# A change to a kernel

A Trainium2 kernel in raw Bass. Each change is traced through the code before it is run; then its result is given, and at the end why.

## The inputs

From the reference program:

~~~python
D_MODEL = 1024
BATCH = 1
SEQ = 1024
DEPTH = 1
DEC_BATCH = 1
DEC_SEQ = 64
PAST_LEN = 128
CHUNK = 64
HEAD_DIM = 64
MIX_WIDTH = D_MODEL
W_A = MIX_WIDTH // 2
W_B = MIX_WIDTH - W_A
H_A = W_A // HEAD_DIM
H_B = W_B // HEAD_DIM
N_PREV_CHUNKS = 8
BAND_CHUNKS = N_PREV_CHUNKS + 1
BAND_PAST = N_PREV_CHUNKS * CHUNK
REL_CLIP = 128
N_REL = 2 * REL_CLIP + 1
Q_BLOCK = 128
N_GROUPS = 4
EXPERTS_PER_GROUP = 8
N_EXPERTS = N_GROUPS * EXPERTS_PER_GROUP
TOP_K_IN_GROUP = 2
D_EXPERT = D_MODEL // 4
IN_COLS = 3 * W_A + H_A + 3 * W_B
SPLITS = (W_A, 2 * W_A, 3 * W_A, 3 * W_A + H_A, 3 * W_A + H_A + W_B, 3 * W_A + H_A + 2 * W_B)
N_MOD = 6
RMS_EPS = 1e-6
ATTN_SCALE = HEAD_DIM ** -0.5
FORGET_BIAS_INIT = 3.0
kernel_name = 'hymba_fox_chunkband_hmoe_stream_step'
~~~

The reference program's inputs, by name, type and shape:

~~~text
x_prompt: float32 [1, 1024, 1024]
x_sample: float32 [1, 64, 1024]
cache_k_a: float32 [1, 1, 128, 8, 64]
cache_v_a: float32 [1, 1, 128, 8, 64]
cache_logf_a: float32 [1, 1, 128, 8]
cache_k_b: float32 [1, 1, 128, 8, 64]
cache_v_b: float32 [1, 1, 128, 8, 64]
c_prompt: float32 [1, 1024]
c_sample: float32 [1, 1024]
w_ada: float32 [1, 1024, 6144]
b_ada: float32 [1, 6144]
norm_mix: float32 [1, 1024]
norm_ffn: float32 [1, 1024]
w_in: float32 [1, 1024, 3080]
b_fgate: float32 [1, 8]
rel_bias: float32 [1, 8, 257]
onorm_a: float32 [1, 512]
onorm_b: float32 [1, 512]
w_out: float32 [1, 1024, 1024]
w_router_group: float32 [1, 1024, 4]
b_router_group: float32 [1, 4]
w_router_expert: float32 [1, 1024, 32]
b_router_expert: float32 [1, 32]
w_gate: float32 [1, 32, 1024, 256]
w_up: float32 [1, 32, 1024, 256]
w_down: float32 [1, 32, 256, 1024]
norm_final: float32 [1024]
~~~

## The kernel

This version passes the check below. Parts that the changes do not touch are left out, as marked.

~~~python
from contextlib import ExitStack
import concourse.bass as bass
from concourse import mybir
F32 = mybir.dt.float32
F32R = mybir.dt.float32r
I32 = mybir.dt.int32
ALU = mybir.AluOpType
ACT = mybir.ActivationFunctionType
AX = mybir.AxisListType
P = 128
D = 1024
NC = D // P
SEQ, DEC, PAST = 1024, 64, 128
NT = SEQ // P
TOK = SEQ + DEC
HD = 64
PAIRS = 4
UNITS = 2 * (NT + 1)
KEYS = SEQ + PAST + DEC
BAND_TILES = 5
BAND = BAND_TILES * P
# ... lines 22 to 47 stand in the diff
HELD = 4
def rows_of(t):
    return DEC if isinstance(t, int) and t == NT else P
def cond_of(t):
    return 1 if isinstance(t, int) and t == NT else 0
def alone(eng, sem, value, waited):
    eng.wait_ge(sem, value)
    eng.sem_inc(waited, 1)
def ahead(i, j, m):
    return (j + m) % 2, i + (j + m) // 2
def rep(ap, dim, n):
    a = ap.unsqueeze(dim)
    shape = list(a.shape)
    shape[dim] = n
    return a.to_broadcast(shape)
class Scope:
# ... lines 64 to 66 left out
    def sb(self, name, shape, dt=F32):
        return self.ctx.enter_context(self.nc.sbuf_tensor(f"{self.name}_{name}_sb", shape, dt))
    def ps(self, name, shape, dt=F32):
        return self.ctx.enter_context(self.nc.psum_tensor(f"{self.name}_{name}_ps", shape, dt))
    def sem(self, name):
        self.sems.append(self.ctx.enter_context(self.nc.semaphore(f"{self.name}_{name}_sem")))
        return self.sems[-1]
class Own:
    def __init__(self, eng, sem, base=0):
        self.eng, self.sem, self.base, self.n = eng, sem, base, 0
    def __call__(self, ins, wait=True):
        ins.then_inc(self.sem, 1)
        self.n += 1
        if wait:
            self.eng.wait_ge(self.sem, self.base + self.n)
def build(nc, a, o):
    with ExitStack() as ctx:
        keep = Scope(nc, ctx, "keep")
        consts = keep.sb("consts", [P, K_END])
# ... lines 86 to 96 stand in the diff
            yrows=nc.dram_tensor("expert_rows", (2 * TOK, D), F32, kind="Internal").ap(),
        )
        with ExitStack() as attention:
            hT = [attention.enter_context(nc.sbuf_tensor(f"hT_{n}", [P, NC, TOK], F32R)) for n in ("hi", "lo")]
# ... lines 101 to 107 left out
            k["w_ld"], k["w_split"] = w_scope.sem("ld"), w_scope.sem("split")
            for group in ("fox", "band"):
                with ExitStack() as c:
# ... lines 111 to 116 stand in the diff
                experts(nc, Scope(nc, c2, "moe"), a, k)
            with ExitStack() as c2:
                finish(nc, Scope(nc, c2, "fin"), a, o, k, g2)
def modulation_rows(pe, w, sc, out):
    parts = P // GROUP
    for kc in range(NC):
        first = GROUP * (kc % parts)
        ins = pe.matmul(out[first:first + GROUP, :], sc[:, kc, :], w[:, kc, :], start=(kc < parts), stop=(kc >= NC - parts))
    return ins
def modulate_in(nc, s, a, o, k, hT):
    consts, vecs, mod = k["consts"], k["vecs"], k["mod"]
# ... lines 128 to 149 left out
    mod_ps = s.ps("mod", [P, 512])
    f_ps = s.ps("f", [P, 3 * 512])
    mod_rows = [s.sb(f"mod_rows{j}", [P, 512]) for j in range(2)]
    vec_ld, c_ld, wf_ld = s.sem("vec_ld"), s.sem("c_ld"), s.sem("wf_ld")
# ... lines 154 to 159 left out
    xT_ready, xT_out_act, xT_out_dve = s.sem("xT_ready"), s.sem("xT_out_act"), s.sem("xT_out_dve")
# ... lines 161 to 165 left out
    xp, xs = a["x_prompt"][0], a["x_sample"][0]
    block = s.ctx.enter_context(nc.Block())
# ... lines 168 to 174 stand in the diff
            load_half(n)
        sp.dma_start(w_f[:, :, :], a["w_f"]).then_inc(wf_ld, 16)
# ... lines 177 to 215 left out
        def load(t, j):
            r = rows_of(t)
            src = xs if r == DEC else xp[bass.ds(t * P, P), :]
            act.dma_start(x[j][0:r, :], src).then_inc(x_ld[j], 16)
        for t in range(2):
            load(t, t)
        own = Own(act, own_act)
# ... lines 223 to 262 left out
        ident = consts[:, K_ID:K_ID + P]
# ... lines 264 to 315 left out
        own = Own(dve, own_dve)
# ... lines 317 to 358 left out
        one = consts[0:8, K_ONES:K_ONES + 1]
# ... lines 360 to 369 left out
    first = max(0, t - BAND_TILES + 1) if group == "band" else 0
    return [(b * P, P, b) for b in range(first, t + 1)]
def attend(nc, s, group, a, o, k, hT, w):
    fox = group == "fox"
    consts, rows_all, waited = k["consts"], k["rows_all"], k["waited"]
    g = 0 if fox else 1
    ident = consts[:, K_ID:K_ID + P]
    h_hi, h_lo = hT
    most = SEQ if fox else BAND
    kv = s.sb("kv", [P, NT + 1, 2, P])
    cache = s.sb("cache", [P, 2, P])
    twice = s.sb("twice", [P, 2, 2, 2, HD])
    q_both = s.sb("q_both", [P, 2, TOK], F32R)
# ... lines 383 to 389 stand in the diff
    rden = s.sb("rden", [P, UNITS])
    if fox:
        bias = s.sb("forget", [P, 2, KEYS])
        ident_r = s.sb("ident_r", [P, P], F32R)
        causal_r = s.sb("causal_r", [P, P], F32R)
# ... lines 395 to 397 left out
    pT_ps = s.ps("pT", [P, NT, P])
    o_ps = [s.ps(f"o{j}", [P, 512]) for j in range(2)]
    banks = [s_ps[n // 2][:, 512 * (n % 2):512 * (n % 2) + 512] for n in range(4)]
    slot = [t % 4 for t in range(NT)] + [1]
    w_ld, w_split = k["w_ld"], k["w_split"]
    cache_ld, bias_ld = s.sem("cache_ld"), s.sem("bias_ld")
    bias_set = None if fox else s.sem("bias_set")
    rows_ready, kv_out, q_twice, k_twice = s.sem("rows_ready"), s.sem("kv_out"), s.sem("q_twice"), s.sem("k_twice")
    T_ready, hi_done, lo_done = s.sem("T_ready"), s.sem("hi_done"), s.sem("lo_done")
    s_ready, max_done, exp_done = s.sem("s_ready"), s.sem("max_done"), s.sem("exp_done")
# ... lines 408 to 413 stand in the diff
    units = [(ORDER[u // 2], u % 2) for u in range(UNITS)]
    keys = [unit_keys(group, t) for t, _ in units]
    chunks = [[(b, min(b + 4, len(kb))) for b in range(0, len(kb), 4)] for kb in keys]
    chunk0 = [sum(len(c) for c in chunks[:u]) for u in range(UNITS + 1)]
    @block.sync
    def _(sp):
# ... lines 420 to 425 left out
        def store_rows(i):
            t0 = 0 if fox else NT - o["k_b_prompt"].shape[0] // P
            for n, name in enumerate(("k", "v")):
                dst = o[f"{name}_{'a' if fox else 'b'}_prompt"][:, bass.ds(i * P, P)]
                sp.dma_start(dst.rearrange("(t p) n -> p t n", p=P), kv[:, t0:NT, n, :]).then_inc(stored, 16)
                dst = o[f"{name}_{'a' if fox else 'b'}_sample"][:, bass.ds(i * P, P)]
                sp.dma_start(dst, kv[0:DEC, NT, n, :]).then_inc(stored, 16)
        if fox:
            load_w(0)
# ... lines 435 to 442 stand in the diff
                sp.dma_start(cache[:, n, :], a[f"cache_{name}_{'a' if fox else 'b'}"][:, bass.ds(i * P, P)])\
                  .then_inc(cache_ld, 16)
            sp.wait_ge(kv_out, TILES * (i + 1))
# ... lines 446 to 486 left out
    def _(pe):
        with pe.Fori(0, PAIRS) as i:
# ... lines 489 to 535 left out
            def transpose(u):
                (t, h), kb = units[u], keys[u]
                r = rows_of(t)
                alone(pe, exp_done, UNITS * i + u + 1, waited)
                for b0, b1 in chunks[u]:
                    for b in range(b0, b1):
# ... lines 542 to 559 stand in the diff
                r = rows_of(ORDER[at])
                alone(pe, oT_out, TILES * i + at + 1, waited)
                pe.transpose(o_ps[at % 2][0:r, P:2 * P], oT[:, 0:r], ident).then_inc(back_ready, 1)
# ... lines 563 to 573 left out
            for u in range(UNITS):
                if u:
                    alone(pe, pT_out, chunk0[UNITS] * i + chunk0[u], waited)
# ... lines 577 to 587 stand in the diff
        if fox:
            for m in range(2):
                kc = slice(4 * m, 4 * m + 4)
                dve.wait_ge(w_split, 2 * m + 1)
                dve.tensor_tensor(w["lo"][:, kc, :], w["raw"][:, :, :], w["hi"][:, kc, :], ALU.subtract).then_inc(w_split, 1)
        with dve.Fori(0, PAIRS) as i:
# ... lines 594 to 608 left out
            def row_max(u):
                (t, h), kb = units[u], keys[u]
                r, n = rows_of(t), sum(b[1] for b in kb)
                alone(dve, s_ready, UNITS * i + u + 1, waited)
                j0 = kb[0][0] if fox else ((BAND_TILES - 1) * P - PAST if t == NT else BAND - n)
                dve.tensor_tensor_reduce(probs[u % 2][0:r, 0:n], s_ps[u % 2][0:r, 0:n], bias[0:r, h, j0:j0 + n],
                                         -SCALE, BIG, ALU.add, ALU.min, nmax[0:r, u:u + 1]).then_inc(max_done, 1)
# ... lines 616 to 630 stand in the diff
            if not fox:
                dve.tensor_scalar(bias[:, :, :], bias[:, :, :], 1.0 / SCALE, None, ALU.mult).then_inc(bias_set, 1)
                alone(dve, bias_set, i + 1, waited)
                dve.memset(bias[P // 2:P, :, 0:HD], NEG)
                dve.memset(bias[0:P // 2, :, BAND - HD:BAND], NEG).then_inc(masks_set, 1)
# ... lines 636 to 652 left out
    def _(act):
        if fox:
            for m in range(2):
# ... lines 656 to 662 stand in the diff
                act.wait_ge(kv_out, TILES * i + t + 1)
                act.wait_ge(T_ready, TS * i + t)
# ... lines 665 to 667 left out
            def upper(t):
# ... lines 669 to 674 left out
                act.activation(k_hi[:, :, k0:k0 + r], bank[:, 2:4, :], ACT.Copy).then_inc(hi_done, 1)
            def exp(u):
                r, n = rows_of(units[u][0]), sum(b[1] for b in keys[u])
                act.wait_ge(max_done, UNITS * i + u + 1)
                act.activation(probs[u % 2][0:r, 0:n], probs[u % 2][0:r, 0:n], ACT.Exp, bias=nmax[0:r, u:u + 1],
# ... lines 680 to 686 stand in the diff
                r = rows_of(t)
                act.wait_ge(back_ready, TILES * i + at + 1)
                act.wait_ge(rden_done, UNITS * i + 2 * at + 2)
                for h in range(2):
                    ins = act.activation(rows_all[0:r, t, bass.ds(i * P + (512 * g + HD * h), HD)],
                                         o_ps[at % 2][0:r, P + HD * h:P + HD * h + HD], ACT.Copy,
                                         scale=rden[0:r, 2 * at + h:2 * at + h + 1])
# ... lines 694 to 711 left out
def mix_out(nc, s, a, o, k, g2):
    consts, vecs, mod, rows_all, table = k["consts"], k["vecs"], k["mod"], k["rows_all"], k["table"]
    waited = k["waited"]
    ident = consts[:, K_ID:K_ID + P]
    ones = consts[:, K_ONES:K_ONES + P]
# ... lines 717 to 722 stand in the diff
    x = s.sb("x", [P, D])
    osq = s.sb("osq", [P, D])
    hs, hr = s.sb("head_ms", [P, 16]), s.sb("head_rstd", [P, 16])
    on = s.sb("on", [P, D])
# ... lines 727 to 730 left out
    h2 = s.sb("h2", [P, D])
# ... lines 732 to 747 left out
    picked = s.sb("picked", [P, NE])
    before = s.sb("before", [P, NE])
    slot = s.sb("slot", [P, NE])
    junk = s.sb("junk", [P, NE])
    slot_f = s.sb("slot_f", [P, 2])
# ... lines 753 to 765 stand in the diff
    ld, gate_cols, gate_ready, gate_out = s.sem("ld"), s.sem("gate_cols"), s.sem("gate_ready"), s.sem("gate_out")
    half_set, scaled, zeroed = s.sem("half_set"), s.sem("scaled"), s.sem("zeroed")
    osq_done, hms_done, hr_done, on_ready = s.sem("osq_done"), s.sem("hms_done"), s.sem("hr_done"), s.sem("on_ready")
    oT_ready, oT_out, y_ready, y_used = s.sem("oT_ready"), s.sem("oT_out"), s.sem("y_ready"), s.sem("y_used")
    x_ld, x1_done, xsq_done, ms_done, rstd_done = (s.sem(n) for n in ("x_ld", "x1_done", "xsq_done", "ms_done", "rstd_done"))
    scaled_h2, h2_ready, h2_stored = s.sem("scaled_h2"), s.sem("h2_ready"), s.sem("h2_stored")
# ... lines 772 to 777 stand in the diff
    GATES = [(G1, g1), (SH2, sh2), (SC2, a2), (G2, g2)]
    LOOP = range(0, NT - 3)
    def over_steps(eng, step):
# ... lines 781 to 788 left out
    def tile_rows(t, r):
        return rows_all[0:r, bass.ds(t, 1), :].rearrange("p a n -> p (a n)")
    @block.sync
    def _(sp):
# ... lines 793 to 798 stand in the diff
                r = rows_of(t)
                sp.wait_ge(x1_done, t)
                sp.dma_start(x[0:r, :], xs if r == DEC else xp[bass.ds(t * P, P), :]).then_inc(x_ld, 16)
# ... lines 802 to 839 left out
    def _(pe):
        pe.wait_ge(gate_cols, 1)
        for n, (sec, _) in enumerate(GATES):
            for cond in range(2):
                m = 2 * n + cond
                dst = (oT_ps, h2T_ps)[m % 2]
                if m >= 2:
                    pe.wait_ge(gate_out, m - 1)
                for c in range(NC):
                    col = a2col[:, c, cond:cond + 1] if sec == SC2 else mod[:, sec, c, cond:cond + 1]
                    ins = pe.matmul(dst[:, c, :], col.to_broadcast([P, P]), ident, start=True, stop=True)
# ... lines 851 to 857 stand in the diff
            for c in range(NC):
                ins = pe.transpose(oT_ps[:, c, 0:r], on[0:r, c * P:(c + 1) * P], ident[0:r, 0:r])
# ... lines 860 to 881 left out
            ins.then_inc(lg_ready, 1)
        def positions(t):
# ... lines 884 to 890 stand in the diff
                transpose_h(n)
# ... lines 892 to 898 left out
                positions(n)
# ... lines 900 to 905 stand in the diff
            _, dst = GATES[m // 2]
            src = (oT_ps, h2T_ps)[m % 2]
            act.wait_ge(gate_ready, m + 1)
            act.activation(dst[:, m % 2, :], src[:, :, :].rearrange("p c n -> p (c n)"), ACT.Copy).then_inc(gate_out, 1)
# ... lines 910 to 934 left out
    @block.vector
# ... lines 936 to 942 stand in the diff
        dve.tensor_copy(tok[:, :, :], consts[:, K_TOK:K_TOK + 4].rearrange("p (a b) -> p a b", a=2)).then_inc(w_own, 1)
# ... lines 944 to 1024 left out
        def step(n):
# ... lines 1026 to 1033 left out
                normalise_o(n + 3)
            if live(n):
# ... lines 1036 to 1068 stand in the diff
    hidden = s.sb("hidden", [P, DE])
    hT = s.sb("hT", [P, 2, P])
    y = [s.sb(f"y{j}", [P, D]) for j in range(2)]
    xT_ps = s.ps("xT", [P, NC, P])
# ... lines 1073 to 1246 stand in the diff
    ya = s.sb("ya", [P, NT + 1, D])
    yb = [s.sb(f"yb{j}", [P, D]) for j in range(2)]
# ... lines 1249 to 1256 left out
        s.sem(n) for n in ("summed", "gated", "x_done", "sq_done", "ms_done", "rstd_done", "out_ready"))
# ... lines 1258 to 1274 left out
        def load(t, j):
            r = rows_of(t)
            sp.dma_start(tile_rows(ya, t), k["yrows"][bass.ds(t * P, r), :]).then_inc(y_ld[j], 16)
            sp.dma_start(yb[j][0:r, :], k["yrows"][bass.ds(t * P + TOK, r), :]).then_inc(y_ld[j], 16)
# ... lines 1279 to 1313 left out
    def _(dve):
# ... lines 1315 to 1321 left out
        def normalise(t, j, nth):
            r = rows_of(t)
            dve.wait_ge(sq_done, t + 1)
            dve.tensor_scalar(ms[0:r, j:j + 1], ms[0:r, j:j + 1], 1.0 / D, EPS, ALU.mult, ALU.add).then_inc(ms_done, 1)
            dve.wait_ge(rstd_done, t + 1)
            dve.scalar_tensor_tensor(tile_rows(ya, t), tile_rows(ya, t), rstd[0:r, j:j + 1], norm[0:r, :],
                                     ALU.mult, ALU.mult).then_inc(out_ready, 1)
# ... lines 1329 to 1335 stand in the diff
    c[:, K_BEFORE:K_BEFORE + P] = i < j
    c[:, K_ONES:K_ONES + P] = 1.0
# ... lines 1338 to 1345 stand in the diff
def kernel(**inputs):
    import numpy as np
# ... lines 1348 to 1359 left out
    vecs = np.concatenate([
        rows(c2).reshape(P, 16), by_partition(x["b_ada"][0]), by_partition(x["norm_mix"][0]),
        by_partition(np.concatenate([x["onorm_a"][0], x["onorm_b"][0]])), by_partition(x["norm_ffn"][0])], 1)
# ... lines 1363 to 1402 left out
~~~

## The check

Each version is built for the chip and then run in the instruction-level simulator with its race detector on. The run must end, and the outputs must be finite and agree with the reference within bounds. A version can fail by a data race, a semaphore race, a deadlock, NaN or inf, wrong values, a read of memory that it has not written, or a refusal by the build. The simulator fills memory that was never written with NaN and refuses most reads of bytes that still belong to an earlier tile.

## Change 1, to the kernel above

~~~diff
--- before.py
+++ after.py
@@ -22,26 +22,31 @@
 NG, EPG, NE = 4, 8, 32
 NR = NG + NE
 DE = 256
-NBLK = (2 * TOK + NE * (P - 1)) // P
-REGION = 9 * P
+BLOCK = 64
+NBLK = (2 * TOK + NE * (BLOCK - 1)) // BLOCK
+ROUNDS = (NBLK + 3) // 4
+QUADS = (ROUNDS + 1) // 2
+REGION = TOK
 DUMMY = NE * REGION
 LISTS = DUMMY + P
-TABLE = NBLK + 4
+SLOTS = 3
+T_START, T_EXPERT, T_SLOT, T_NEED, T_HELD, T_FREE, T_ROUNDS, T_LOADS = 0, 2 * P, 3 * P, 4 * P, 5 * P, 6 * P, 7 * P, 7 * P + 1
+TABLE = 7 * P + 2
 SCALE = HD ** -0.5
 EPS = 1e-6
 NEG = -1e30 / SCALE
 FAR = 1 << 20
 BIG = 1e38
 V_C, V_BADA, V_NMIX, V_ONORM, V_NFFN, V_END = 0, 16, 64, 72, 80, 88
-K_ID, K_CAUSAL, K_BEFORE, K_ONES = 0, P, 2 * P, 3 * P
-K_PRIG = 4 * P
+K_ID, K_ONES = 0, P
+K_PRIG = 2 * P
 K_PRIE = K_PRIG + NG
 K_BASE = K_PRIE + NE
-K_THR = K_BASE + NE
-K_BLK = K_THR + 9
-K_TOK = K_BLK + TABLE
+K_TOK = K_BASE + NE
 K_SUM = K_TOK + 4
 K_END = K_SUM + 2
+K_CAUSAL, K_BEFORE = K_END, K_END + P
+K_ALL = K_END + 2 * P
 SH1, SC1, G1, SH2, SC2, G2 = range(6)
 HALVES = 12
 GROUP = 32
@@ -86,11 +91,10 @@
         vecs = keep.sb("vecs", [P, V_END])
         mod = keep.sb("mod", [P, 6, NC, 2])
         rows_all = keep.sb("rows_all", [P, NT + 1, D])
-        table = keep.sb("table", [1, 2 + 2 * TABLE], I32)
         waited = keep.sem("waited")
         k = dict(
             waited=waited,
-            consts=consts, vecs=vecs, mod=mod, rows_all=rows_all, table=table,
+            consts=consts, vecs=vecs, mod=mod, rows_all=rows_all,
             forget=nc.dram_tensor("forget_bias", (8, KEYS), F32, kind="Internal").ap(),
             h2=nc.dram_tensor("h2_rows", (TOK, D), F32, kind="Internal").ap(),
             lists=nc.dram_tensor("lists", (LISTS, 4), I32, kind="Internal").ap(),
@@ -111,6 +115,7 @@
                     attend(nc, Scope(nc, c, group), group, a, o, k, hT, w)
         with ExitStack() as c:
             g2 = c.enter_context(nc.sbuf_tensor("gate2_rows", [P, 2, D], F32))
+            k["table"] = c.enter_context(nc.sbuf_tensor("block_table", [1, TABLE], I32))
             with ExitStack() as c2:
                 mix_out(nc, Scope(nc, c2, "mix"), a, o, k, g2)
             with ExitStack() as c2:
@@ -168,7 +173,7 @@
     @block.sync
     def _(sp):
         sp.dma_start(vecs[:, :], a["vecs"]).then_inc(vec_ld, 16)
-        sp.dma_start(consts[:, :], a["consts"]).then_inc(c_ld, 16)
+        sp.dma_start(consts[:, :], a["consts"][:, 0:K_END]).then_inc(c_ld, 16)
         def load_half(n):
             sp.dma_start(w_ada[n % HELD][:, :, :], a["w_ada"][n]).then_inc(w_ld[n % HELD], 16)
         for n in range(HELD):
@@ -383,7 +388,7 @@
     k_hi = s.sb("k_hi", [P, 2, KEYS], F32R)
     k_lo = s.sb("k_lo", [P, 2, KEYS], F32R)
     probs = [s.sb(f"probs{j}", [P, most]) for j in range(2)]
-    pT = [s.sb(f"pT{j}", [P, most // P, P]) for j in range(2)]
+    pT = [s.sb(f"pT{j}", [P, most // P, P]) for j in range(3)]
     oT = s.sb("oT", [P, P])
     nmax = s.sb("nmax", [P, UNITS])
     denom = s.sb("denom", [P, UNITS])
@@ -408,6 +413,7 @@
     pT_ready, pT_out, o_ready, oT_out, back_ready, rden_done, o_out = (
         s.sem(n) for n in ("pT_ready", "pT_out", "o_ready", "oT_out", "back_ready", "rden_done", "o_out"))
     stored, masks_set = s.sem("stored"), s.sem("masks_set")
+    causal_ld = s.sem("causal_ld") if fox else None
     block = s.ctx.enter_context(nc.Block())
     TILES, TS = NT + 1, NT + 2
     ORDER = [0, 4, 1, 5, 2, 6, 3, 7, NT]
@@ -435,8 +441,8 @@
             for sem in k["past"]:
                 sp.sem_clear(sem)
         with sp.Fori(0, PAIRS) as i:
-            sp.wait_ge(o_ready, UNITS * i)
-            sp.wait_ge(max_done, UNITS * i)
+            alone(sp, o_ready, TILES * i, waited)
+            alone(sp, max_done, UNITS * i, waited)
             src = k["forget"][bass.ds(2 * i, 2), :] if fox else None
             sp.dma_start(bias[:, :, :], rep(src, 0, P) if fox else a["rel"][:, bass.ds(2 * i, 2), :]).then_inc(bias_ld, 16)
             for n, name in enumerate(("k", "v")):
@@ -542,18 +548,18 @@
                         m = kb[b][1]
                         ins = pe.transpose(pT_ps[0:m, b, 0:r], probs[u % 2][0:r, b * P:b * P + m], ident[0:r, 0:r])
                     ins.then_inc(pT_ready, 1)
-            def values(u):
-                (t, h), kb = units[u], keys[u]
+            def values(at):
+                u = 2 * at
+                kb = keys[u]
+                t = ORDER[at]
                 r = rows_of(t)
-                at = u // 2
-                if at >= 2 and h == 0:
+                if at >= 2:
                     alone(pe, o_out, TILES * i + at - 1, waited)
-                for n, (b0, b1) in enumerate(chunks[u]):
-                    alone(pe, pT_out, chunk0[UNITS] * i + chunk0[u] + n + 1, waited)
-                    for b in range(b0, b1):
-                        _, m, vt = kb[b]
+                alone(pe, pT_out, chunk0[UNITS] * i + chunk0[u + 2], waited)
+                for b, (_, m, vt) in enumerate(kb):
+                    for h in range(2):
                         v = cache[0:m, 1, HD * h:HD * h + HD] if vt == "cache" else kv[0:m, vt, 1, HD * h:HD * h + HD]
-                        ins = pe.matmul(o_ps[at % 2][HD * h:HD * h + HD, 0:r], v, pT[u % 2][0:m, b, 0:r],
+                        ins = pe.matmul(o_ps[at % 2][HD * h:HD * h + HD, 0:r], v, pT[(u + h) % 3][0:m, b, 0:r],
                                         start=(b == 0), stop=(b == len(kb) - 1))
                 ins.then_inc(o_ready, 1)
             def to_rows(at):
@@ -577,11 +583,11 @@
                 transpose(u)
                 if u + 2 < UNITS:
                     scores(u + 2)
-                if u:
-                    values(u - 1)
+                if u % 2 == 0 and u >= 2:
+                    values(u // 2 - 1)
                 if u % 2 == 1 and u >= 3:
                     to_rows(u // 2 - 1)
-            values(UNITS - 1)
+            values(TILES - 1)
             to_rows(TILES - 1)
     @block.vector
     def _(dve):
@@ -616,15 +622,15 @@
             def move_pT(u):
                 (t, h), kb = units[u], keys[u]
                 r = rows_of(t)
-                if u >= 2:
-                    alone(dve, o_ready, UNITS * i + u - 1, waited)
+                if u >= 3:
+                    alone(dve, o_ready, TILES * i + (u - 3) // 2 + 1, waited)
                 for n, (b0, b1) in enumerate(chunks[u]):
                     dve.wait_ge(pT_ready, chunk0[UNITS] * i + chunk0[u] + n + 1)
                     if t == NT:
-                        dve.tensor_copy(pT[u % 2][:, 0, 0:r], pT_ps[:, 0, 0:r])
-                        ins = dve.tensor_copy(pT[u % 2][0:DEC, 1, 0:r], pT_ps[0:DEC, 1, 0:r])
+                        dve.tensor_copy(pT[u % 3][:, 0, 0:r], pT_ps[:, 0, 0:r])
+                        ins = dve.tensor_copy(pT[u % 3][0:DEC, 1, 0:r], pT_ps[0:DEC, 1, 0:r])
                     else:
-                        ins = dve.tensor_copy(pT[u % 2][:, b0:b1, :], pT_ps[:, b0:b1, :])
+                        ins = dve.tensor_copy(pT[u % 3][:, b0:b1, :], pT_ps[:, b0:b1, :])
                     ins.then_inc(pT_out, 1)
                 dve.reciprocal(rden[0:r, u:u + 1], denom[0:r, u:u + 1]).then_inc(rden_done, 1)
             alone(dve, bias_ld, 16 * (i + 1), waited)
@@ -656,7 +662,9 @@
                 act.wait_ge(w_ld, 16 * (m + 1))
                 act.activation(w["hi"][:, 4 * m:4 * m + 4, :], w["raw"][:, :, :], ACT.Copy).then_inc(w_split, 1)
             act.activation(ident_r[:, :], ident, ACT.Copy).then_inc(masks_set, 1)
-            act.activation(causal_r[:, :], consts[:, K_CAUSAL:K_CAUSAL + P], ACT.Copy).then_inc(masks_set, 1)
+            act.dma_start(probs[0][:, 0:P], a["consts"][:, K_CAUSAL:K_CAUSAL + P]).then_inc(causal_ld, 16)
+            act.wait_ge(causal_ld, 16)
+            act.activation(causal_r[:, :], probs[0][:, 0:P], ACT.Copy).then_inc(masks_set, 1)
         with act.Fori(0, PAIRS) as i:
             def q_rows(t):
                 r = rows_of(t)
@@ -680,7 +688,7 @@
                                scale=-1.0, accum_out=denom[0:r, u:u + 1]).then_inc(exp_done, 1)
             def columns_out(at):
                 r = rows_of(ORDER[at])
-                act.wait_ge(o_ready, UNITS * i + 2 * at + 2)
+                act.wait_ge(o_ready, TILES * i + at + 1)
                 act.activation(oT[:, 0:r], o_ps[at % 2][:, 0:r], ACT.Copy).then_inc(oT_out, 1)
             def rows_out(at):
                 t = ORDER[at]
@@ -717,6 +725,7 @@
     w_out = s.sb("w_out", [P, NC, D])
     w_r = s.sb("w_r", [P, NC, NR])
     b_r = s.sb("b_r", [P, NR])
+    earlier = s.sb("earlier", [P, P])
     g1, sh2, a2 = (s.sb(n, [P, 2, D]) for n in ("gate1_rows", "shift2_rows", "scale2_rows"))
     a2col = s.sb("a2col", [P, NC, 2])
     half = s.sb("minus_half", [P, 2 * NG * 2])
@@ -753,13 +762,12 @@
     slot_i = s.sb("slot_i", [P, 2], I32)
     tok = s.sb("tok", [P, 2, 2])
     entry = s.sb("entry", [P, 2, 4], I32)
-    cnt = s.sb("cnt", [1, NE])
-    need = s.sb("need", [1, NE, 9])
-    nb, cb = s.sb("nb", [1, NE]), s.sb("cb", [1, NE])
-    done = s.sb("done", [1, TABLE, NE])
-    eb, bb, start = s.sb("eb", [1, TABLE]), s.sb("bb", [1, TABLE]), s.sb("start", [1, TABLE])
-    pairs = s.sb("pairs", [1, NBLK // 2])
-    steps = s.sb("steps", [1, 1])
+    nb_i, half_i, rounds_i = s.sb("nb_i", [P, NE], I32), s.sb("half_i", [P, 1], I32), s.sb("rounds_i", [P, 1], I32)
+    nb = s.sb("nb", [P, 2, NE])
+    first, some, ended, rank = (s.sb(n, [P, 2 * NE]) for n in ("first", "some", "ended", "rank"))
+    done, spare = s.sb("done", [P, 2 * NE]), s.sb("spare", [P, 2 * NE])
+    steps, beyond, at, passed, over, place = (s.sb(n, [P, 1]) for n in ("steps", "beyond", "at", "passed", "over", "place"))
+    cols = s.sb("cols", [P, 9])
     oT_ps, h2T_ps = s.ps("oT", [P, NC, P]), s.ps("h2T", [P, NC, P])
     y_ps = s.ps("y", [P, D])
     lg_ps, pos_ps = s.ps("lg", [P, 512]), s.ps("pos", [P, 512])
@@ -772,6 +780,7 @@
     h2T_ready, h2T_out, lg_ready, lg_used = s.sem("h2T_ready"), s.sem("h2T_out"), s.sem("lg_ready"), s.sem("lg_used")
     dg_done, eg_done, dv_done, ev_done = s.sem("dg_done"), s.sem("eg_done"), s.sem("dv_done"), s.sem("ev_done")
     picked_done, pos_ready, slots_done, listed = (s.sem(n) for n in ("picked_done", "pos_ready", "slots_done", "listed"))
+    cols_done, table_ready = s.sem("cols_done"), s.sem("table_ready")
     cnt_ready, own_dve, w_own, g_own = s.sem("cnt_ready"), s.sem("own_dve"), s.sem("w_own"), s.sem("g_own")
     xp, xs = a["x_prompt"][0], a["x_sample"][0]
     block = s.ctx.enter_context(nc.Block())
@@ -793,6 +802,7 @@
         sp.dma_start(w_out[:, :, :], a["w_out"]).then_inc(ld, 16)
         sp.dma_start(w_r[:, :, :], a["w_r"]).then_inc(ld, 16)
         sp.dma_start(b_r[:, :], rep(a["b_r"], 0, P)).then_inc(ld, 16)
+        sp.dma_start(earlier[:, :], a["consts"][:, K_BEFORE:K_BEFORE + P]).then_inc(ld, 16)
         def step(n):
             t = n + 1
             if live(t):
@@ -851,7 +861,7 @@
                 ins.then_inc(gate_ready, 1)
         pe.wait_ge(gate_out, 2 * len(GATES))
         pe.wait_ge(scaled, NC)
-        pe.wait_ge(ld, 48)
+        pe.wait_ge(ld, 64)
         def transpose_o(t):
             r = rows_of(t)
             pe.wait_ge(on_ready, t + 1)
@@ -884,7 +894,7 @@
             r = rows_of(t)
             pe.wait_ge(picked_done, t + 1)
             pe.wait_ge(slots_done, t)
-            pe.matmul(pos_ps[0:r, 0:NE], consts[0:r, K_BEFORE:K_BEFORE + r], picked[0:r, :], start=True, stop=False)
+            pe.matmul(pos_ps[0:r, 0:NE], earlier[0:r, 0:r], picked[0:r, :], start=True, stop=False)
             pe.matmul(pos_ps[0:r, 0:NE], ones[:, 0:r], before[:, :], start=False, stop=True).then_inc(pos_ready, 1)
         def step(n):
             if live(n):
@@ -900,6 +910,12 @@
         over_steps(pe, step)
         pe.wait_ge(slots_done, NT + 1)
         pe.matmul(pos_ps[:, 64:64 + NE], ones, before[:, :], start=True, stop=True).then_inc(cnt_ready, 1)
+        pe.wait_ge(cols_done, 1)
+        for n in range(7):
+            pe.matmul(y_ps[0:1, n * P:(n + 1) * P], cols[:, n:n + 1], ident, start=True, stop=True)
+        for n in range(2):
+            ins = pe.matmul(y_ps[0:1, 7 * P + n:7 * P + n + 1], cols[:, 7 + n:8 + n], ident[:, 0:1], start=True, stop=True)
+        ins.then_inc(table_ready, 1)
     @block.scalar
     def _(act):
         for m in range(2 * len(GATES)):
@@ -936,7 +952,7 @@
     def _(dve):
         dve.scalar_tensor_tensor(a2col[:, :, :], mod[:, SC2, :, :], 1.0, rep(vecs[:, V_NFFN:V_NFFN + 8], 2, 2),
                                  ALU.add, ALU.mult).then_inc(gate_cols, 1)
-        dve.wait_ge(ld, 48)
+        dve.wait_ge(ld, 64)
         for c in range(NC):
             dve.tensor_scalar(w_out[:, c, :], w_out[:, c, :], vecs[:, V_ONORM + c:V_ONORM + c + 1], None, ALU.mult)\
                .then_inc(scaled, 1)
@@ -1036,33 +1052,70 @@
                 pick(n)
         over_steps(dve, step)
         dve.wait_ge(slots_done, NT + 1)
+        index = consts[:, K_TOK:K_TOK + 1]
         own = Own(dve, g_own)
         dve.wait_ge(cnt_ready, 1)
-        own(dve.tensor_copy(cnt[:, :], pos_ps[0:1, 64:64 + NE]))
-        own(dve.tensor_tensor(need[:, :, :], rep(cnt[:, :], 2, 9), rep(consts[0:1, K_THR:K_THR + 9], 1, NE), ALU.is_gt))
-        own(dve.tensor_reduce(nb[:, :], need[:, :, :], AX.X, ALU.add))
-        own(dve.tensor_tensor_scan(cb[:, :], ones[0:1, 0:NE], nb[:, :], 0.0, ALU.mult, ALU.add))
-        blk = consts[0:1, K_BLK:K_BLK + TABLE]
-        own(dve.tensor_tensor(done[:, :, :], rep(cb[:, :], 1, TABLE), rep(blk, 2, NE), ALU.is_le))
-        own(dve.tensor_reduce(eb[:, :], done[:, :, :], AX.X, ALU.add))
-        own(dve.tensor_tensor(done[:, :, :], done[:, :, :], rep(nb[:, :], 1, TABLE), ALU.mult))
-        own(dve.tensor_reduce(bb[:, :], done[:, :, :], AX.X, ALU.add))
-        own(dve.tensor_tensor(bb[:, :], blk, bb[:, :], ALU.subtract))
-        own(dve.tensor_scalar(bb[:, :], bb[:, :], float(P), None, ALU.mult))
-        own(dve.scalar_tensor_tensor(start[:, :], eb[:, :], float(REGION), bb[:, :], ALU.mult, ALU.add))
-        own(dve.tensor_scalar(table[:, 2 + TABLE:2 + 2 * TABLE], start[:, :], float(DUMMY), None, ALU.min))
-        own(dve.tensor_scalar(table[:, 2:2 + TABLE], eb[:, :], float(NE - 1), None, ALU.min))
-        even = consts[0:1, K_BLK:K_BLK + NBLK].rearrange("p (n two) -> p n two", two=2)[:, :, 0]
-        own(dve.tensor_scalar(pairs[:, :], even, cb[:, NE - 1:NE], None, ALU.is_lt))
-        own(dve.tensor_reduce(steps[:, :], pairs[:, :], AX.X, ALU.add))
-        own(dve.tensor_copy(table[:, 0:1], steps[:, :]))
+        cnt = pos_ps[:, 64:64 + NE]
+        one = ones[:, 0:2 * NE]
+        own(dve.tensor_scalar(nb_i[:, :], cnt, float(BLOCK - 1), None, ALU.add))
+        own(dve.tensor_scalar(nb_i[:, :], nb_i[:, :], 6, None, ALU.logical_shift_right))
+        own(dve.tensor_copy(nb[:, 1, :], nb_i[:, :]))
+        own(dve.scalar_tensor_tensor(nb[:, 0, :], nb[:, 1, :], 1.0, nb[:, 1, :], ALU.is_gt, ALU.mult))
+        own(dve.tensor_tensor(nb[:, 1, :], nb[:, 1, :], nb[:, 0, :], ALU.subtract))
+        blocks = nb[:, :, :].rearrange("p a n -> p (a n)")
+        own(dve.tensor_scalar(some[:, :], blocks, 0.0, None, ALU.is_gt))
+        own(dve.tensor_tensor_scan(ended[:, :], one, blocks, 0.0, ALU.mult, ALU.add))
+        own(dve.tensor_tensor_scan(rank[:, :], one, some[:, :], 0.0, ALU.mult, ALU.add))
+        own(dve.tensor_tensor(first[:, :], ended[:, :], blocks, ALU.subtract))
+        total = ended[:, 2 * NE - 1:2 * NE]
+        own(dve.tensor_scalar(half_i[:, :], total, 1.0, None, ALU.add))
+        own(dve.tensor_scalar(half_i[:, :], half_i[:, :], 1, None, ALU.logical_shift_right))
+        own(dve.tensor_copy(steps[:, :], half_i[:, :]))
+        own(dve.tensor_scalar(rounds_i[:, :], steps[:, :], 1.0, None, ALU.add))
+        own(dve.tensor_scalar(rounds_i[:, :], rounds_i[:, :], 1, None, ALU.logical_shift_right))
+        own(dve.tensor_copy(cols[:, 7:8], rounds_i[:, :]))
+        own(dve.scalar_tensor_tensor(spare[:, :], first[:, :], steps[:, 0:1], some[:, :], ALU.is_lt, ALU.mult))
+        own(dve.tensor_reduce(cols[:, 8:9], spare[:, :], AX.X, ALU.add))
+        own(dve.tensor_scalar(beyond[:, :], index, steps[:, 0:1], float(P), ALU.is_ge, ALU.mult))
+        for lane in range(2):
+            own(dve.tensor_tensor(place[:, :], index, (beyond, steps)[lane][:, :], ALU.add))
+            own(dve.tensor_scalar(done[:, :], ended[:, :], place[:, 0:1], None, ALU.is_le))
+            own(dve.tensor_reduce(at[:, :], done[:, :], AX.X, ALU.add))
+            own(dve.tensor_tensor_reduce(spare[:, :], done[:, :], blocks, 1.0, 0.0, ALU.mult, ALU.add, passed[:, :]))
+            own(dve.tensor_tensor(passed[:, :], place[:, :], passed[:, :], ALU.subtract))
+            own(dve.tensor_scalar(passed[:, :], passed[:, :], float(BLOCK), None, ALU.mult))
+            own(dve.tensor_scalar(over[:, :], at[:, :], float(NE), -float(NE), ALU.is_ge, ALU.mult))
+            own(dve.tensor_tensor(at[:, :], at[:, :], over[:, :], ALU.add))
+            own(dve.scalar_tensor_tensor(passed[:, :], at[:, :], float(REGION), passed[:, :], ALU.mult, ALU.add))
+            own(dve.tensor_scalar(cols[:, lane:lane + 1], passed[:, :], float(DUMMY), None, ALU.min))
+            if lane == 1:
+                own(dve.tensor_scalar(cols[:, 2:3], at[:, :], float(NE - 1), None, ALU.min))
+            else:
+                own(dve.tensor_tensor_reduce(spare[:, :], done[:, :], some[:, :], 1.0, 0.0, ALU.mult, ALU.add, place[:, :]))
+                own(dve.tensor_scalar(place[:, :], place[:, :], 1.0, None, ALU.add))
+                own(dve.tensor_tensor(cols[:, 4:5], place[:, :], cols[:, 8:9], ALU.min))
+                own(dve.tensor_scalar(place[:, :], cols[:, 4:5], -1.0, None, ALU.add))
+                own(dve.tensor_scalar(half_i[:, :], place[:, :], 86.0, None, ALU.mult))
+                own(dve.tensor_scalar(half_i[:, :], half_i[:, :], 8, None, ALU.logical_shift_right))
+                own(dve.tensor_copy(over[:, :], half_i[:, :]))
+                own(dve.scalar_tensor_tensor(cols[:, 3:4], over[:, :], -float(SLOTS), place[:, :], ALU.mult, ALU.add))
+        own(dve.tensor_scalar(done[:, :], rank[:, :], index, None, ALU.is_le))
+        own(dve.tensor_reduce(at[:, :], done[:, :], AX.X, ALU.add))
+        own(dve.tensor_scalar(over[:, :], at[:, :], float(NE), -float(NE), ALU.is_ge, ALU.mult))
+        own(dve.tensor_tensor(at[:, :], at[:, :], over[:, :], ALU.add))
+        own(dve.tensor_scalar(cols[:, 5:6], at[:, :], float(NE - 1), None, ALU.min))
+        own(dve.tensor_scalar(done[:, :], rank[:, :], -1.0, index, ALU.add, ALU.is_le))
+        own(dve.tensor_tensor_reduce(spare[:, :], done[:, :], blocks, 1.0, 0.0, ALU.mult, ALU.add, passed[:, :]))
+        dve.tensor_tensor(cols[:, 6:7], passed[:, :], steps[:, :], ALU.min).then_inc(cols_done, 1)
+        dve.wait_ge(table_ready, 1)
+        own(dve.tensor_copy(table[:, :], y_ps[0:1, 0:TABLE]))
 def experts(nc, s, a, k):
     consts, table, waited = k["consts"], k["table"], k["waited"]
     ident = consts[:, K_ID:K_ID + P]
-    w_gu = [s.sb(f"w_gu{j}", [P, NC, 2 * DE]) for j in range(2)]
-    w_dn = [s.sb(f"w_dn{j}", [P, 2, D]) for j in range(2)]
-    g_list = [s.sb(f"gather_list{j}", [P, 4], I32) for j in range(2)]
-    s_list = [s.sb(f"scatter_list{j}", [P, 4], I32) for j in range(2)]
+    a_gu, a_dn = s.sb("a_gu", [P, SLOTS, NC, 2 * DE]), s.sb("a_dn", [P, SLOTS, 2, D])
+    b_gu = [s.sb(f"b_gu{j}", [P, NC, 2 * DE]) for j in range(2)]
+    b_dn = [s.sb(f"b_dn{j}", [P, 2, D]) for j in range(2)]
+    entry = [s.sb(f"entries{r}", [P, 4], I32) for r in range(4)]
     x = [s.sb(f"x{j}", [P, D]) for j in range(2)]
     xT = s.sb("xT", [P, NC, P])
     gate = s.sb("gate", [P, DE])
@@ -1073,174 +1126,190 @@
     gu_ps = [s.ps(f"gu{j}", [P, 512]) for j in range(2)]
     hT_ps = s.ps("hT", [P, 512])
     y_ps = s.ps("y", [P, D])
-    gu_ld, dn_ld, gl_ld, sl_ld, gathered, scattered = (
-        [s.sem(f"{n}{j}") for j in range(2)] for n in ("gu_ld", "dn_ld", "gl_ld", "sl_ld", "gathered", "scattered"))
+    listed, gathered, scattered, gu_ld, dn_ld = (
+        [s.sem(f"{n}{j}") for j in range(2)] for n in ("listed", "gathered", "scattered", "gu_ld", "dn_ld"))
+    slot_ld = [s.sem(f"slot_ld{n}") for n in range(SLOTS)]
+    loaded = s.sem("loaded")
     cleared, xT_ready, xT_out_act, xT_out_dve = (s.sem(n) for n in ("cleared", "xT_ready", "xT_out_act", "xT_out_dve"))
     gu_ready, gate_done, hidden_done, hT_ready, hT_out = (
         s.sem(n) for n in ("gu_ready", "gate_done", "hidden_done", "hT_ready", "hT_out"))
     y_ready, y_out_act, y_out_dve = s.sem("y_ready"), s.sem("y_out_act"), s.sem("y_out_dve")
     block = s.ctx.enter_context(nc.Block())
+    LANE = [slice(BLOCK * m, BLOCK * m + BLOCK) for m in range(2)]
+    def look(eng, first, n, low, high):
+        return eng.value_load(table[0:1, bass.ds(n + first, 1)], min_val=low, max_val=high)
     def steps(eng, body):
-        n = eng.value_load(table[0:1, 0:1], min_val=1, max_val=NBLK // 2)
-        with eng.Fori(0, NBLK // 2) as i:
-            with eng.If(i < n):
-                for j in range(2):
-                    body(i, j)
-            with eng.Else():
-                eng.nop()
+        n = look(eng, T_ROUNDS, 0, 1, ROUNDS)
+        with eng.Fori(0, QUADS) as i:
+            for h in range(2):
+                with eng.If(2 * i + h < n):
+                    for j in range(2):
+                        body(4 * i + (2 * h + j), 2 * i + h, j, 2 * h + j, n)
+                with eng.Else():
+                    eng.nop()
         return n
+    def weights(eng, ex, gu, dn, gu_sem, dn_sem):
+        if gu is not None:
+            eng.dma_start(gu, a["w_gu"][bass.ds(ex, 1)].rearrange("a p k n -> p (a k) n")).then_inc(gu_sem, 16)
+        if dn is not None:
+            eng.dma_start(dn, a["w_dn"][bass.ds(ex, 1)].rearrange("a p k n -> p (a k) n")).then_inc(dn_sem, 16)
     @block.sync
     def _(sp):
-        def expert(b):
-            return sp.value_load(table[0:1, bass.ds(b + 2, 1)], min_val=0, max_val=NE - 1)
-        def start(b):
-            return sp.value_load(table[0:1, bass.ds(b + (2 + TABLE), 1)], min_val=0, max_val=DUMMY)
-        def gate_up(ex, j):
-            sp.dma_start(w_gu[j][:, :, :], a["w_gu"][bass.ds(ex, 1)].rearrange("a p k n -> p (a k) n")).then_inc(gu_ld[j], 16)
-        def down(ex, j):
-            sp.dma_start(w_dn[j][:, :, :], a["w_dn"][bass.ds(ex, 1)].rearrange("a p k n -> p (a k) n")).then_inc(dn_ld[j], 16)
-        def entries(first, dst, sem):
-            sp.dma_start(dst[:, :], k["lists"][bass.ds(first, P), :]).then_inc(sem, 16)
-        for j in range(2):
-            entries(start(j), g_list[j], gl_ld[j])
-            gate_up(expert(j), j)
-        for j in range(2):
-            first = start(2 + j)
-            sp.wait_ge(gathered[j], 16)
-            entries(first, g_list[j], gl_ld[j])
-        down(expert(0), 0)
-        entries(start(0), s_list[0], sl_ld[0])
-        def body(i, j):
-            b = 2 * i + j
-            e2, e1, s4, s1 = expert(b + 2), expert(b + 1), start(b + 4), start(b + 1)
-            alone(sp, gu_ready, b + 1, waited)
-            gate_up(e2, j)
-            alone(sp, y_ready, b, waited)
-            down(e1, 1 - j)
-            q, n = ahead(i, j, 2)
-            alone(sp, gathered[q], 16 * (n + 1), waited)
-            entries(s4, g_list[j], gl_ld[j])
-            alone(sp, scattered[1 - j], 16 * (i + j), waited)
-            entries(s1, s_list[1 - j], sl_ld[1 - j])
-        n = steps(sp, body)
-        alone(sp, gu_ld[0], 16 * n + 16, waited)
-        alone(sp, gu_ld[1], 16 * n + 16, waited)
-        alone(sp, dn_ld[0], 16 * n + 16, waited)
-        alone(sp, dn_ld[1], 16 * n, waited)
-        alone(sp, gl_ld[0], 16 * n + 32, waited)
-        alone(sp, gl_ld[1], 16 * n + 32, waited)
-        alone(sp, sl_ld[0], 16 * n + 16, waited)
-        alone(sp, sl_ld[1], 16 * n, waited)
+        def load(m):
+            r = m % SLOTS
+            weights(sp, look(sp, T_HELD, m, 0, NE - 1), a_gu[:, r, :, :], a_dn[:, r, :, :], slot_ld[r], slot_ld[r])
+        def landed(m):
+            sp.wait_ge(slot_ld[m % SLOTS], 32 * (m // SLOTS + 1))
+            sp.sem_inc(loaded, 1)
+        loads = look(sp, T_LOADS, 0, 1, NE)
+        def where(m, body):
+            with sp.If(loads > m):
+                body(m)
+            with sp.Else():
+                sp.nop()
+        def follow(m):
+            last = look(sp, T_FREE, m - SLOTS, 1, 2 * ROUNDS)
+            alone(sp, y_ready, last, waited)
+            load(m)
+        load(0)
+        for m in range(1, SLOTS):
+            where(m, load)
+        landed(0)
+        for m in range(NE - 1):
+            where(m + 1, landed)
+            if m + SLOTS < NE:
+                where(m + SLOTS, follow)
     @block.gpsimd
     def _(pool):
         for j in range(2):
             pool.memset(x[j][:, :], 0.0).then_inc(cleared, 1)
         pool.wait_ge(cleared, 2)
-        def gather(j, nth):
-            alone(pool, gl_ld[j], 16 * (nth + 1), waited)
-            pool.indirect_dma_start(x[j][:, :], None, k["h2"], bass.IndirectOffsetOnAxis(ap=g_list[j][:, 0:1], axis=0),
+        def gather(j, nth, r):
+            alone(pool, listed[j], 32 * (nth + 1), waited)
+            pool.indirect_dma_start(x[j][:, :], None, k["h2"], bass.IndirectOffsetOnAxis(ap=entry[r][:, 0:1], axis=0),
                                     bounds_check=TOK - 1, oob_is_err=False).then_inc(gathered[j], 16)
-        gather(0, 0)
-        gather(1, 0)
-        pool.wait_ge(xT_ready, 1)
-        gather(0, 1)
-        def body(i, j):
-            b = 2 * i + j
-            pool.wait_ge(xT_ready, b + 2)
-            gather(*ahead(i, j, 3))
-            pool.wait_ge(sl_ld[j], 16 * (i + 1))
-            pool.wait_ge(y_out_act, b + 1)
-            alone(pool, y_out_dve, b + 1, waited)
-            pool.indirect_dma_start(k["yrows"], bass.IndirectOffsetOnAxis(ap=s_list[j][:, 1:2], axis=0), y[j][:, :], None,
+        gather(0, 0, 0)
+        gather(1, 0, 1)
+        def body(p, u, j, r, n):
+            pool.wait_ge(xT_ready, p + 1)
+            gather(j, u + 1, (r + 2) % 4)
+            pool.wait_ge(y_out_act, p + 1)
+            alone(pool, y_out_dve, p + 1, waited)
+            pool.indirect_dma_start(k["yrows"], bass.IndirectOffsetOnAxis(ap=entry[r][:, 1:2], axis=0), y[j][:, :], None,
                                     bounds_check=2 * TOK - 1, oob_is_err=False).then_inc(scattered[j], 16)
         n = steps(pool, body)
-        alone(pool, scattered[0], 16 * n, waited)
-        alone(pool, scattered[1], 16 * n, waited)
-        alone(pool, gathered[0], 16 * n + 32, waited)
-        alone(pool, gathered[1], 16 * n + 16, waited)
+        for j in range(2):
+            alone(pool, scattered[j], 16 * n, waited)
+            alone(pool, gathered[j], 16 * n + 16, waited)
     @block.tensor
     def _(pe):
-        def transpose_x(j, nth):
-            pe.wait_ge(gathered[j], 16 * (nth + 1))
+        def transpose_x(j, u):
+            pe.wait_ge(gathered[j], 16 * (u + 1))
             for c in range(NC):
                 ins = pe.transpose(xT_ps[:, c, :], x[j][:, c * P:(c + 1) * P], ident)
             ins.then_inc(xT_ready, 1)
-        def gate_up(j, nth):
-            b = 2 * nth + j
-            pe.wait_ge(gu_ld[j], 16 * (nth + 1))
-            pe.wait_ge(xT_out_act, b + 1)
-            pe.wait_ge(xT_out_dve, b + 1)
+        def gate_up(p, u, j):
+            slot = look(pe, T_SLOT, p, 0, SLOTS - 1)
+            need = look(pe, T_NEED, p, 1, NE)
+            alone(pe, loaded, need, waited)
+            alone(pe, gu_ld[j], 16 * (u + 1), waited)
+            alone(pe, xT_out_act, p + 1, waited)
+            pe.wait_ge(xT_out_dve, p + 1)
             for c in range(NC):
-                ins = pe.matmul(gu_ps[j][:, :], xT[:, c, :], w_gu[j][:, c, :], start=(c == 0), stop=(c == NC - 1))
+                pe.matmul(gu_ps[j][LANE[0], :], xT[:, c, LANE[0]],
+                          a_gu[:, bass.ds(slot, 1), c, :].rearrange("p a n -> p (a n)"),
+                          start=(c == 0), stop=(c == NC - 1))
+                ins = pe.matmul(gu_ps[j][LANE[1], :], xT[:, c, LANE[1]], b_gu[j][:, c, :],
+                                start=(c == 0), stop=(c == NC - 1))
             ins.then_inc(gu_ready, 1)
-        def transpose_hidden(b):
-            pe.wait_ge(hidden_done, b + 1)
+        def transpose_hidden(p):
+            pe.wait_ge(hidden_done, p + 1)
             for c in range(2):
                 ins = pe.transpose(hT_ps[:, c * P:(c + 1) * P], hidden[:, c * P:(c + 1) * P], ident)
             ins.then_inc(hT_ready, 1)
-        def down(j, nth):
-            b = 2 * nth + j
-            pe.wait_ge(dn_ld[j], 16 * (nth + 1))
-            pe.wait_ge(hT_out, b + 1)
-            pe.wait_ge(y_out_act, b)
-            pe.wait_ge(y_out_dve, b)
+        def down(p, u, j):
+            slot = look(pe, T_SLOT, p, 0, SLOTS - 1)
+            alone(pe, dn_ld[j], 16 * (u + 1), waited)
+            alone(pe, hT_out, p + 1, waited)
+            alone(pe, y_out_act, p, waited)
+            pe.wait_ge(y_out_dve, p)
             for n in range(2):
+                cols = slice(512 * n, 512 * n + 512)
                 for c in range(2):
-                    ins = pe.matmul(y_ps[:, 512 * n:512 * n + 512], hT[:, c, :], w_dn[j][:, c, 512 * n:512 * n + 512],
+                    pe.matmul(y_ps[LANE[0], cols], hT[:, c, LANE[0]],
+                              a_dn[:, bass.ds(slot, 1), c, cols].rearrange("p a n -> p (a n)"),
+                              start=(c == 0), stop=(c == 1))
+                    ins = pe.matmul(y_ps[LANE[1], cols], hT[:, c, LANE[1]], b_dn[j][:, c, cols],
                                     start=(c == 0), stop=(c == 1))
             ins.then_inc(y_ready, 1)
         transpose_x(0, 0)
-        gate_up(0, 0)
+        gate_up(0, 0, 0)
         transpose_x(1, 0)
-        def body(i, j):
-            gate_up(*ahead(i, j, 1))
-            transpose_hidden(2 * i + j)
-            transpose_x(*ahead(i, j, 2))
-            down(j, i)
+        def body(p, u, j, r, n):
+            gate_up(p + 1, u + j, 1 - j)
+            transpose_hidden(p)
+            transpose_x(j, u + 1)
+            down(p, u, j)
         steps(pe, body)
     @block.scalar
     def _(act):
-        def move_xT(b):
-            act.wait_ge(xT_ready, b + 1)
+        def lists(p, r, sem):
+            for m in range(2):
+                start = look(act, T_START + P * m, p, 0, DUMMY)
+                act.dma_start(entry[r][LANE[m], :], k["lists"][bass.ds(start, BLOCK), :]).then_inc(sem, 16)
+        def expert(p):
+            return look(act, T_EXPERT, p, 0, NE - 1)
+        def move_xT(p):
+            act.wait_ge(xT_ready, p + 1)
             act.activation(xT[:, 0:4, :], xT_ps[:, 0:4, :], ACT.Copy).then_inc(xT_out_act, 1)
-        def silu(b, j):
-            act.wait_ge(gu_ready, b + 1)
-            act.wait_ge(hidden_done, b)
+        def silu(p, j):
+            act.wait_ge(gu_ready, p + 1)
+            act.wait_ge(hidden_done, p)
             act.activation(gate[:, :], gu_ps[j][:, 0:DE], ACT.Silu).then_inc(gate_done, 1)
+        for p in range(3):
+            lists(p, p, listed[p % 2])
+            if p < 2:
+                weights(act, expert(p), b_gu[p][:, :, :], b_dn[p][:, :, :], gu_ld[p], dn_ld[p])
         move_xT(0)
         silu(0, 0)
         move_xT(1)
-        def body(i, j):
-            b = 2 * i + j
-            move_xT(b + 2)
-            act.wait_ge(y_ready, b + 1)
-            act.wait_ge(sl_ld[j], 16 * (i + 1))
-            act.activation(y[j][:, 0:512], y_ps[:, 0:512], ACT.Copy, scale=s_list[j][:, 2:3].bitcast(F32))\
-               .then_inc(y_out_act, 1)
-            silu(b + 1, 1 - j)
-        steps(act, body)
+        def body(p, u, j, r, n):
+            with act.If(u + 1 < n):
+                weights(act, expert(p + 2), b_gu[j][:, :, :], None, gu_ld[j], None)
+            with act.Else():
+                act.sem_inc(gu_ld[j], 16)
+            move_xT(p + 2)
+            act.wait_ge(y_ready, p + 1)
+            act.activation(y[j][:, 0:512], y_ps[:, 0:512], ACT.Copy, scale=entry[r][:, 2:3].bitcast(F32))               .then_inc(y_out_act, 1)
+            with act.If(u + 1 < n):
+                weights(act, expert(p + 2), None, b_dn[j][:, :, :], None, dn_ld[j])
+            with act.Else():
+                act.nop()
+            silu(p + 1, 1 - j)
+            alone(act, scattered[1 - j], 16 * (u + j), waited)
+            lists(p + 3, (r + 3) % 4, listed[1 - j])
+        n = steps(act, body)
+        alone(act, listed[0], 32 * n + 64, waited)
+        alone(act, listed[1], 32 * n + 32, waited)
     @block.vector
     def _(dve):
-        def move_xT(b):
-            dve.wait_ge(xT_ready, b + 1)
+        def move_xT(p):
+            dve.wait_ge(xT_ready, p + 1)
             dve.tensor_copy(xT[:, 4:8, :], xT_ps[:, 4:8, :]).then_inc(xT_out_dve, 1)
-        def gate_times_up(b, j):
-            dve.wait_ge(gate_done, b + 1)
-            dve.wait_ge(hT_ready, b)
+        def gate_times_up(p, j):
+            dve.wait_ge(gate_done, p + 1)
+            dve.wait_ge(hT_ready, p)
             dve.tensor_tensor(hidden[:, :], gate[:, :], gu_ps[j][:, DE:2 * DE], ALU.mult).then_inc(hidden_done, 1)
         move_xT(0)
         gate_times_up(0, 0)
         move_xT(1)
-        def body(i, j):
-            b = 2 * i + j
-            dve.wait_ge(hT_ready, b + 1)
+        def body(p, u, j, r, n):
+            dve.wait_ge(hT_ready, p + 1)
             dve.tensor_copy(hT[:, :, :], hT_ps[:, 0:2 * P].rearrange("p (c n) -> p c n", c=2)).then_inc(hT_out, 1)
-            move_xT(b + 2)
-            dve.wait_ge(y_ready, b + 1)
-            dve.wait_ge(sl_ld[j], 16 * (i + 1))
-            dve.tensor_scalar(y[j][:, 512:1024], y_ps[:, 512:1024], s_list[j][:, 2:3].bitcast(F32), None, ALU.mult)\
-               .then_inc(y_out_dve, 1)
-            gate_times_up(b + 1, 1 - j)
+            move_xT(p + 2)
+            dve.wait_ge(y_ready, p + 1)
+            dve.tensor_scalar(y[j][:, 512:1024], y_ps[:, 512:1024], entry[r][:, 2:3].bitcast(F32), None, ALU.mult)               .then_inc(y_out_dve, 1)
+            gate_times_up(p + 1, 1 - j)
         steps(dve, body)
 def finish(nc, s, a, o, k, g2):
     rows_all = k["rows_all"]
@@ -1329,7 +1398,7 @@
         in_turn(dve, residual, normalise)
 def constants():
     import numpy as np
-    c = np.zeros((P, K_END), np.float32)
+    c = np.zeros((P, K_ALL), np.float32)
     i, j = np.arange(P)[:, None], np.arange(P)[None, :]
     c[:, K_ID:K_ID + P] = i == j
     c[:, K_CAUSAL:K_CAUSAL + P] = np.where(j <= i, 0.0, NEG)
@@ -1338,8 +1407,6 @@
     c[:, K_PRIG:K_PRIG + NG] = NG - np.arange(NG)
     c[:, K_PRIE:K_PRIE + NE] = NE - np.arange(NE)
     c[:, K_BASE:K_BASE + NE] = REGION * np.arange(NE)
-    c[:, K_THR:K_THR + 9] = P * np.arange(9)
-    c[:, K_BLK:K_BLK + TABLE] = np.arange(TABLE)
     c[:, K_TOK:K_TOK + 4] = np.arange(P)[:, None] + np.array([0, 0, 0, TOK])
     c[:, K_SUM:K_SUM + 2] = i % GROUP == np.arange(2)
     return c
~~~

### Trace

1. Hunks in order.
 - Constants: `BLOCK = 64`, `NBLK` 65, `ROUNDS` 17, `QUADS` 9, `REGION` 1088, `TABLE` 898, and a shorter resident `consts`.
 - `build`: `table` moves from `keep` to the scope of `g2`.
 - `modulate_in`: only the first `K_END` columns are loaded.
 - `attend`: three `pT` buffers, `causal_ld`, `values(at)` for both heads, `o_ready` counted per tile, causal mask staged in `probs[0]`.
 - `mix_out`: `earlier`, new table arithmetic, `cols`, nine matmuls into `y_ps`, `table_ready`.
 - `experts`: lanes of 64 rows, held slots `a_gu`/`a_dn`, `b_gu`/`b_dn`, four `entry` buffers, and semaphores `listed`, `slot_ld`, `loaded`.
 - `constants`: layout follows.

2. Does the `pT` ring lose an ordering? Unit u writes `pT[u % 3]`, last used by unit u-3, whose tile is (u-3)//2. `alone(dve, o_ready, TILES * i + (u - 3) // 2 + 1, waited)` waits for that tile: u=3 and u=4 wait for tile 0, u=5 for tile 1, u=17 for tile 7. PE issues `values(0)` in trip u=2, before `transpose(3)`, so there is no cycle. The last trip issues `values(TILES - 1)` outside the loop. `columns_out(at)` waits `TILES * i + at + 1`, which matches one increment per tile. In the next pair the first three slots are rewritten after `pT_ready` from transposes that PE issues behind `values(8)`; the Trainium skill's PSUM page states that matmuls complete in program order. This closes.

3. Interleaved heads in `values`: h=0 writes partitions 0-63 and h=1 writes 64-127 of one bank. Each `start` therefore clears different quadrants, and by that PSUM page groups in different quadrants are independent. The lanes of `gu_ps` and `y_ps` in `experts` follow the same partition split. Both close.

4. Causal staging: `act.wait_ge(causal_ld, 16)` stands before the read of `probs[0]`, and the copy raises `masks_set`. The first later writer of `probs[0]` is `row_max(0)` after `s_ready`. The `scores` lines that consume `causal_r` are left out, so the wait there cannot be quoted. `masks_set` keeps its count of increments, and nothing printed is wrong.

5. Space in `experts`, bytes per partition: `a_gu` 49152, `a_dn` 24576, `b_gu` 32768, `b_dn` 16384, `x` and `y` 16384, `xT` 4096, the small tiles 3136; total 146496. Resident: `rows_all` 36864, `g2` 8192, `table` 3592, `consts` 1320, `vecs` 352, `mod` 384; total 50704. The sum is 197200, below about 212992. The `attend` total cannot be formed because lines are left out; `pT` adds 4096 and the shorter `consts` and moved `table` give back part.

6. Table arithmetic. `nb_i` is (cnt+63)>>6. Multi-block experts come first, then single-block ones, in 64 entries. Division by `SLOTS` is `place*86 >> 8`: place 31 gives 2666>>8 = 10, place 2 gives 0, place 3 gives 1. Past the total, `at` is 64, brought to 32 by `over`, so the start is at least 32*1088 = `DUMMY` and is clamped. `T_FREE` at entry m sums blocks of rank at most m+1, the end of entry m. Reads reach index 2*17-1+3 = 36, inside 128. Columns 0 to 8 are all written before `cols_done`. The nine matmuls reach column 897, none crossing a bank. This closes.

7. Weight slots. `load(m)` raises `slot_ld[m % 3]` twice by 16, and `landed(m)` waits 32*(m//3+1). `follow(m+3)` comes after `landed(m)`, so only one load per semaphore is in flight, and it waits `y_ready` to the `T_FREE` count. `loaded` is raised by one queue. For `b_gu[j]`, the reload in body p follows `silu(p)`, which waited `gu_ready` p+1; for `b_dn[j]` it follows `y_ready` p+1. The trailing `gate_up(2n)` waits `gu_ld[0]` at 16(n+1), supplied by `act.sem_inc(gu_ld[j], 16)`. This closes.

8. Does DVE still wait before overwriting `y[j]`, now that its `sl_ld` wait is gone? At p=2 it needs scatter 0 done. ACT in body 1 waits `scattered[0]` at 16, then issues `lists(4)`. `gather` of pair 4 waits for that list, PE transposes pair 4 before `down(2)`, and DVE waits for `y_ready` 3. The chain orders the write. The same ACT wait covers `entry[(r + 3) % 4]`, last used by pair p-1: p=1 waits `scattered[0]` 16, p=2 waits `scattered[1]` 16. This closes.

9. `listed`, steady state. Body p issues `lists(p + 3, ..., listed[1 - j])`; the previous user of that semaphore is pair p+1. ACT has already passed `move_xT(p + 2)`, whose transpose follows that of pair p+1, which needed its gather and so its list. Only one list per semaphore is then outstanding.

10. `listed`, prologue. ACT runs `for p in range(3): lists(p, p, listed[p % 2])`. Trip 0 issues two DMAs on `listed[0]`, into `entry[0]` rows 0-63 and 64-127. Trip 1 issues two on `listed[1]`. Trip 2 issues two more on `listed[0]`, into `entry[2]`. Between trips stand only `value_load` and weight DMAs; no wait stops trip 2 until trip 0 has landed or `gather(0, 0, 0)` has consumed its count.

11. The consumer is `alone(pool, listed[j], 32 * (nth + 1), waited)`, with threshold 32 for `gather(0, 0, 0)`. Four DMAs, 64 increments, may be in flight against it. Could ACT's queue order keep the first two increments first? The Trainium skill's DMA page says completion is not FIFO per issuing engine. It also says that two DMAs in flight sharing one semaphore can let a wait pass before the earlier one has fully landed. So one DMA of `lists(0)` and one of `lists(2)`, or a mixture of engine increments, can make 32 while part of `entry[0]` is missing.

12. Could another wait on Pool cover it? Before this gather Pool waits only for `cleared`. The removed prologue had `sp.wait_ge(gathered[j], 16)` before the second use of `gl_ld[j]`; its counterpart is absent. The suspicion of step 10 stands. The consequence would be a gather with unwritten offsets in `entry[0]`, but the ambiguous wait is the fault itself.

13. Deadlock in `experts`: gather p+2 needs `lists(p+2)`, issued at the end of ACT body p-1, which needs scatter p-2 and `y_ready` p. Both come earlier in the pipeline, and the prologue supplies lists 0 to 2. No cycle appears.

14. Weighing: the printed arithmetic, rings and lane layouts hold. The one fault is the prologue reuse of `listed[0]`, present in program order on every run because trip 2 has no wait. The race detector is expected to report that different increments can meet the wait for 32. Stale offsets would be the later effect on an unlucky schedule. The remaining doubt is the unseen `attend` space total and how strictly DMAs on one queue are judged.

Verdict before the run: it fails with a semaphore race (chance of passing: 17 in 100).

### Result

The version failed with a semaphore race.

~~~text
SemaphoreRace: Pool (I-6858) waits for semaphore $226 moe_listed0_sem >= 32, which can be met by Activation (I-7821) (incremented it to 16), Activation (I-7835) (incremented it to 32) and also by Activation (I-7915) (incremented it to 48), Activation (I-7929) (incremented it to 64): on hardware the wait may pass after either.
~~~

## Trying a fix

Steps 10 and 11 found this fault. Pool's wait for `moe_listed0_sem >= 32` belongs to `gather(0, 0, 0)`; Activation's increments to 16 and 32 are `lists(0)`, those to 48 and 64 are `lists(2)`. A repair can order trip 2 after the first two completions.

~~~diff
--- before.py
+++ after.py
@@ -1268,4 +1268,6 @@
             act.activation(gate[:, :], gu_ps[j][:, 0:DE], ACT.Silu).then_inc(gate_done, 1)
         for p in range(3):
+            if p == 2:
+                alone(act, listed[0], 32, waited)
             lists(p, p, listed[p % 2])
             if p < 2:
~~~

Activation now issues `lists(2)` only after both DMAs of `lists(0)` have landed, so the later increments follow every increment that Pool's wait for 32 counts. The awaited DMAs depend on no other engine, so no cycle arises, and the final counts 32 * n + 64 and 32 * n + 32 stay right. In the loop the transposes separate reuses of each `listed`. The remaining risk is a second fault hidden by this one, in the left-out lines or in the table values. Chance of passing: 76 in 100.

The patched version passed the check.

The run confirms that the wait on `listed[0]` ends the race and brings no deadlock; the patched version was not run on a chip. It cures the fault: the increments of `lists(2)` now follow those that Pool's wait counts. It gives up the overlap of `lists(2)` with `lists(0)`, and `move_xT(0)` stands behind the wait too. A wait for `gathered[0]` at 16 in the same place would also serve.

## Why change 1 failed

An increment that a wait for at least a count did not count is safe when it is ordered after the wait, or after the increments that the wait counted. The increments of `lists(2)` were ordered after neither. The Trainium skill's DMA page states the effect: with two DMAs in flight on one semaphore, a wait can pass before the earlier one has fully landed. The two DMAs of `lists(0)` may share it, since the wait for 32 counts both in full. Before the change, SP's wait for the first gather gave the order.

A chip is exposed: the gather could read unwritten offsets in `entry[0]`. It is probably rare, since 6 MiB of weights are queued between the two lists (not run).

The trace in hindsight. The forecast of the trace was right. Steps 10 and 11 decided it, and step 12 rightly found no other wait covering Pool's first gather. Recounting gives the same space sum (197200), table indices, slot counts and steady-state `listed` order. The `attend` space total and the `causal_r` consumer in step 4 rested on left-out lines. The patched version keeps both unchanged and passed, so it settles them for the check, along with the deadlock question of step 13. It settles nothing about the chip.

To carry over. When a prologue is rewritten so that one engine fills several buffers ahead by DMA, check for each semaphore whose second use the first wait does not count that its issuer first waits for the increments that the first wait counts, or for something downstream of that wait. The steady-state loop may have that order while the prologue lacks it.
